# A change to a kernel

A Trainium2 kernel in Tile. Each change is traced through the code before it is run; then its result is given, and at the end why.

## The inputs

From the reference program:

~~~python
D_MODEL = 1024
BATCH = 1
SEQ = 256
DEPTH = 2
HGRN_HEADS = 8
HGRN_EXPAND = 128
HGRN_VDIM = 128
HGRN_KEY_WIDTH = HGRN_HEADS * HGRN_EXPAND
HGRN_VAL_WIDTH = HGRN_HEADS * HGRN_VDIM
HGRN_SCALE = HGRN_EXPAND ** -0.5
CHUNK = 64
F_MIN = 1e-6
CONV_CH = D_MODEL
CONV_K = 3
D_FF = 2816
N_EXPERTS = 8
TOP_K = 2
EPS = 1e-6
N_DENSE = (DEPTH + 1) // 2
N_MOE = DEPTH // 2
IN_SPLITS = (HGRN_KEY_WIDTH, HGRN_KEY_WIDTH, HGRN_VAL_WIDTH, HGRN_VAL_WIDTH,
             CONV_CH, CONV_CH, CONV_CH, D_MODEL, D_MODEL)
IN_WIDTH = sum(IN_SPLITS)
kernel_name = "hgrn2_shortconv_gated_merge_moe"
_drawn_inputs = setup_inputs
def setup_inputs(seed: int = 0) -> dict:
    key = jax.random.key(seed)
    ks = jax.random.split(key, 20)
    nrm = lambda k, shape, fan_in: jax.random.normal(k, shape, jnp.float32) * (fan_in ** -0.5)
    gain = lambda k, shape: 1.0 + 0.05 * jax.random.normal(k, shape, jnp.float32)
    return {
        "x": jax.random.normal(ks[0], (BATCH, SEQ, D_MODEL), jnp.float32),
        "w_in": nrm(ks[1], (DEPTH, D_MODEL, IN_WIDTH), D_MODEL),
        "lower_bounds": 0.1 * jax.random.normal(ks[2], (DEPTH, HGRN_KEY_WIDTH), jnp.float32),
        "hgrn_norm_w": gain(ks[3], (DEPTH, HGRN_VDIM)),
        "conv_w": nrm(ks[4], (DEPTH, CONV_K, CONV_CH), CONV_K),
        "w_proj_hgrn": nrm(ks[5], (DEPTH, HGRN_VAL_WIDTH, D_MODEL), HGRN_VAL_WIDTH),
        "w_proj_conv": nrm(ks[6], (DEPTH, CONV_CH, D_MODEL), CONV_CH),
        "w_out": nrm(ks[7], (DEPTH, D_MODEL, D_MODEL), D_MODEL),
        "norm_mix": gain(ks[8], (DEPTH, D_MODEL)),
        "norm_ffn": gain(ks[9], (DEPTH, D_MODEL)),
        "dense_w1": nrm(ks[10], (N_DENSE, D_MODEL, D_FF), D_MODEL),
        "dense_w3": nrm(ks[11], (N_DENSE, D_MODEL, D_FF), D_MODEL),
        "dense_w2": nrm(ks[12], (N_DENSE, D_FF, D_MODEL), D_FF),
        "router_w": nrm(ks[13], (N_MOE, D_MODEL, N_EXPERTS), D_MODEL),
        "expert_w1": nrm(ks[14], (N_MOE, N_EXPERTS, D_MODEL, D_FF), D_MODEL),
        "expert_w3": nrm(ks[15], (N_MOE, N_EXPERTS, D_MODEL, D_FF), D_MODEL),
        "expert_w2": nrm(ks[16], (N_MOE, N_EXPERTS, D_FF, D_MODEL), D_FF),
        "final_norm": gain(ks[17], (D_MODEL,)),
    }
def setup_inputs(seed=0):
    import zlib
    import numpy as np
    out = dict(_drawn_inputs(seed))
    spreads = {}
    factors = {'lower_bounds': 4.987}
    for name, (base, spread) in spreads.items():
        noise = np.random.default_rng([zlib.crc32(name.encode()), seed]).standard_normal(out[name].shape)
        drawn = base * np.exp(spread * noise) if base else spread * noise
        out[name] = __import__('jax').numpy.asarray(drawn.astype(out[name].dtype))
    for name, factor in factors.items():
        out[name] = (out[name] * factor).astype(out[name].dtype)
    return out
~~~

## The kernel

This version passes the check below. Parts that the changes do not touch are left out, as marked.

~~~python
from contextlib import ExitStack
import concourse.bass as bass
import concourse.tile as tile
from concourse import mybir
from concourse._compat import with_exitstack
from concourse.masks import make_identity
F32 = mybir.dt.float32
F32R = mybir.dt.float32r
I32 = mybir.dt.int32
AF = mybir.ActivationFunctionType
ALU = mybir.AluOpType
AX = mybir.AxisListType
D = 1024
KT = D // 128
S = 256
TT = S // 128
H = 8
NL = 2
FF = 2816
NE = 8
EPS = 1e-6
F_MIN = 1e-6
QSCALE = 128 ** -0.5
FCH = [(c, min(512, FF - c)) for c in range(0, FF, 512)]
@with_exitstack
def trunk_kernel(ctx: ExitStack, tc: tile.TileContext, x, w_in, lower_bounds, hgrn_norm_w, conv_w,
# ... lines 27 to 29 left out
    PS = bass.MemoryType.PSUM
    consts = ctx.enter_context(tc.tile_pool(name="consts", bufs=1))
    raws = ctx.enter_context(tc.tile_pool(name="raws", bufs=4))
    his = ctx.enter_context(tc.tile_pool(name="his", bufs=3))
    los = ctx.enter_context(tc.tile_pool(name="los", bufs=2))
    big = ctx.enter_context(tc.tile_pool(name="big", bufs=1))
    small = ctx.enter_context(tc.tile_pool(name="small", bufs=2))
    psum = ctx.enter_context(tc.tile_pool(name="psum", bufs=2, space=PS))
    def bc_row(ap1d, n):
        return bass.AP(tensor=ap1d.tensor, offset=ap1d.offset, ap=[[0, 128], [1, n]])
    def split(src, hi, lo):
        nc.scalar.activation(hi, src, AF.Copy)
        nc.vector.tensor_tensor(lo, src, hi.bitcast(F32), op=ALU.subtract)
    ring = {"raw": [None], "lo": [None], "n": {"raw": 0, "lo": 0}}
    def from_ring(kind, pool, shape, dt):
        slots_ = ring[kind]
        tag = slots_[ring["n"][kind] % len(slots_)]
        ring["n"][kind] += 1
        if tag is None:
            return pool.tile(shape, dt, tag=kind, name="w" + kind)
        return big.tile(shape, dt, tag=tag, name="w" + kind)
    def wload(src2d, k0, nk, c0, ncol):
        ap = src2d[k0 * 128:(k0 + nk) * 128, c0:c0 + ncol].rearrange("(k p) c -> p k c", p=128)
        r = from_ring("raw", raws, [128, nk, ncol], F32)
        nc.sync.dma_start(r, ap)
        hi = his.tile([128, nk, ncol], F32R, tag="hi", name="whi")
        lo = from_ring("lo", los, [128, nk, ncol], F32R)
        split(r, hi, lo)
        return hi, lo
    beside = []
    def tick():
        while beside:
            try:
                next(beside[0])
                return
            except StopIteration:
                beside.pop(0)
    def flush(left=0):
        while len(beside) > left:
            tick()
    def mm_cols(src2d, c0, ncol, hh, hl):
        nct = ncol // 128
        ps = psum.tile([128, nct, S], F32, tag="mm", name="psb")
        nh = (KT * ncol + 2047) // 2048
        per = KT // nh
        for half in range(nh):
            wh, wl = wload(src2d, half * per, per, c0, ncol)
            for k in range(per):
                kt = half * per + k
                for ct in range(nct):
                    cs = slice(ct * 128, ct * 128 + 128)
                    first = kt == 0 and ct % 2 == 0
                    last = kt == KT - 1
                    o = ps[:, ct, :]
                    nc.tensor.matmul(o, wh[:, k, cs], hh[:, kt, :], start=first, stop=False,
                                     skip_group_check=True)
                    nc.tensor.matmul(o, wh[:, k, cs], hl[:, kt, :], start=False, stop=False,
                                     skip_group_check=True)
                    nc.tensor.matmul(o, wl[:, k, cs], hh[:, kt, :], start=False, stop=last,
                                     skip_group_check=True)
            tick()
        return ps
    def mm_toks(src2d, c0, hh, hl):
        ps = psum.tile([128, TT, 512], F32, tag="mm", name="psa")
        for half in range(2):
            wh, wl = wload(src2d, half * 4, 4, c0, 512)
            for k in range(4):
                kt = half * 4 + k
                for t in range(TT):
                    ts = slice(t * 128, t * 128 + 128)
                    o = ps[:, t, :]
                    nc.tensor.matmul(o, hh[:, kt, ts], wh[:, k, :], start=kt == 0, stop=False)
                    nc.tensor.matmul(o, hh[:, kt, ts], wl[:, k, :], start=False, stop=False)
                    nc.tensor.matmul(o, hl[:, kt, ts], wh[:, k, :], start=False, stop=kt == KT - 1)
            tick()
        return ps
    xt = consts.tile([128, TT, D], F32, name="xt")
    xsrc = x[0].rearrange("(t p) d -> p t d", p=128)
    prow = consts.tile([104, 128], F32, name="prow")
    nc.sync.dma_start(xt[:, 0, :], xsrc[:, 0, :])
    nc.sync.dma_start(xt[:, 1, :], xsrc[:, 1, :])
    LB, CONV, MIX, FFN_, FIN = 0, 16, 64, 80, 96
# ... lines 112 to 116 left out
    ident = consts.tile([128, 128], F32, name="ident")
    make_identity(nc, ident)
    mhalf = consts.tile([128, 2 * H], F32, name="mhalf")
    nc.vector.memset(mhalf, -0.5)
    msq = consts.tile([128, 2, TT], F32, name="msq")
    rstd = consts.tile([128, TT], F32, name="rstd")
    def square(t, dh, junk):
        cs = slice(dh * 512, dh * 512 + 512)
        nc.scalar.activation(junk[:, t, cs], xt[:, t, cs], AF.Square, scale=1.0 / 32,
                             accum_out=msq[:, dh, t:t + 1])
    def make_rstd():
        nc.vector.scalar_tensor_tensor(rstd, msq[:, 0, :], EPS, msq[:, 1, :], op0=ALU.add, op1=ALU.add)
        nc.gpsimd.tensor_tensor(rstd, rstd, mhalf[:, 0:TT], op=ALU.pow)
    def big8(tag, shape, dt=F32):
        return big.tile(shape, dt, tag=tag, name=tag)
    def normed(h):
        make_rstd()
        nc.vector.tensor_scalar(h[:, 0, :], xt[:, 0, :], rstd[:, 0:1], None, op0=ALU.mult)
        nc.scalar.activation(h[:, 1, :], xt[:, 1, :], AF.Copy, scale=rstd[:, 1:2])
    h0 = big8("tokA", [128, TT, D])
    for t in range(TT):
# ... lines 138 to 140 left out
    pcp = psum.tile([128, 512], F32, tag="o", name="pcp")
    nc.tensor.transpose(pcp[:, 0:104], prow, ident[0:104, 0:104])
    pcol = consts.tile([128, 104], F32, name="pcol")
    nc.vector.tensor_copy(pcol, pcp[:, 0:104])
    def to_cols(src, tags, w=None):
        hh, hl = (big8(tag, [128, KT, S], F32R) for tag in tags)
        for j in range(KT // 2):
            ps = psum.tile([128, 2, S], F32, tag="so"[j % 2], name="pst")
            for i in range(2):
                kt = 2 * j + i
                for t in range(TT):
                    nc.tensor.transpose(ps[:, i, t * 128:t * 128 + 128],
                                        src[:, t, kt * 128:kt * 128 + 128], ident)
            if w is None:
                split(ps, hh[:, 2 * j:2 * j + 2, :], hl[:, 2 * j:2 * j + 2, :])
            else:
                for i in range(2):
                    kt = 2 * j + i
                    scaled_split(ps[:, i, :], pcol[:, w + kt:w + kt + 1], hh[:, kt, :], hl[:, kt, :])
        return hh, hl
    def scaled_split(src, wcol, hi, lo):
        nc.scalar.activation(hi, src, AF.Copy, scale=wcol)
        nc.vector.scalar_tensor_tensor(lo, src, wcol, hi.bitcast(F32), op0=ALU.mult, op1=ALU.subtract)
    mix0 = to_cols(h0, ("hlA", "hlB"), MIX)
    lb = consts.tile([128, NL, H], F32, name="lb")
    om = consts.tile([128, NL, H], F32, name="om")
    l0, l1 = pcol[:, 0:8], pcol[:, 8:16]
    sm = consts.tile([128, 6, H], F32, name="sm")
    mx, e0, e1, sinv, s0, s1 = (sm[:, i, :] for i in range(6))
# ... lines 170 to 175 left out
    nc.vector.tensor_tensor(s0, e0, sinv, op=ALU.mult)
    nc.vector.tensor_tensor(s1, e1, sinv, op=ALU.mult)
    nc.vector.tensor_tensor(lb[:, 0, :], s0, s0, op=ALU.subtract)
    nc.vector.tensor_tensor(lb[:, 1, :], s0, s1, op=ALU.add)
    nc.vector.tensor_tensor(lb[:, 1, :], lb[:, 1, :], s0, op=ALU.subtract)
    nc.vector.tensor_scalar(om, lb, -1.0, 1.0, op0=ALU.mult, op1=ALU.add)
    bmask = consts.tile([128, 16, 8], F32, name="bmask")
    nc.gpsimd.memset(bmask, 1.0)
    nc.gpsimd.affine_select(out=bmask, in_=bmask, pattern=[[-8, 16], [0, 8]], compare_op=ALU.is_ge,
                            fill=0.0, base=0, channel_multiplier=1)
    nc.gpsimd.affine_select(out=bmask, in_=bmask, pattern=[[8, 16], [1, 8]], compare_op=ALU.is_ge,
                            fill=0.0, base=0, channel_multiplier=-1)
    levels = [8, 16, 32, 64]
    masks = {}
    for m in levels:
        mk = consts.tile([128, 64 // m, m], F32, name=f"mask{m}")
        nc.gpsimd.memset(mk, 1.0)
        nc.gpsimd.affine_select(out=mk, in_=mk, pattern=[[-2 * m, 64 // m], [0, m]],
                                compare_op=ALU.is_ge, fill=0.0, base=0, channel_multiplier=1)
        nc.gpsimd.affine_select(out=mk, in_=mk, pattern=[[2 * m, 64 // m], [0, m]],
                                compare_op=ALU.is_ge, fill=0.0, base=m - 1, channel_multiplier=-1)
        masks[m] = mk
    def scores(fc, kk, qq, st):
        mul = lambda o, a, b: nc.vector.tensor_tensor(o, a, b, op=ALU.mult)
        rc = big8("bu", [128, 2, 1024])
        for g in range(2):
# ... lines 202 to 217 left out
            for t in range(TT):
                ts = slice(t * 128, t * 128 + 128)
                ps = psum.tile([128, 4, 128], F32, tag="s", name="psd")
# ... lines 221 to 231 left out
            for m in levels:
                nb = 64 // m
                for t in range(TT):
                    ps = psum.tile([128, 4, nb, m], F32, tag="s", name="psl")
                    qv = qq[g][:, :, t * 128:t * 128 + 128].rearrange("p h (b r) -> p h b r", r=2 * m)
                    for i in range(4):
                        nc.tensor.matmul(ps[:, i], kk[g][:, i, t * 128:t * 128 + 128],
                                         qv[:, i, :, m:2 * m], start=i == 0, stop=True,
                                         skip_group_check=True)
                    sv = st[g][t].rearrange("p h (b r) -> p h b r", r=2 * m)
                    for i in range(4):
                        nc.vector.copy_predicated(sv[:, i, :, m:2 * m], masks[m].bitcast(I32), ps[:, i])
                n2 = 1024 // (2 * m)
                tv, kv, qv = (a.rearrange("p (b r) -> p b r", r=2 * m) for a in (fl, kf, qf))
                ta, tb = tv[:, :, 0:1], tv[:, :, m:m + 1]
                mul(kv[:, :, 0:m], kv[:, :, 0:m], tb.to_broadcast([128, n2, m]))
# ... lines 248 to 251 left out
            ps = psum.tile([128, 4, 128], F32, tag="s", name="psx")
# ... lines 253 to 257 left out
    def readout(st, v, gw, on):
        oss = small.tile([128, TT * H], F32, tag="oss", name="oss")
        orr = small.tile([128, TT * H], F32, tag="orr", name="orr")
        for t in range(TT):
            for g in range(2):
                ps = psum.tile([128, 4, 128], F32, tag="o", name="pso")
# ... lines 264 to 280 left out
                nc.gpsimd.tensor_tensor(r, r, mhalf[:, 0:4], op=ALU.pow)
                yield
                for i in range(4):
                    hs = slice((g * 4 + i) * 128, (g * 4 + i) * 128 + 128)
                    nc.vector.scalar_tensor_tensor(on[:, t, hs], ps[:, i, :], orr[:, c0 + i:c0 + i + 1],
                                                   gw[:, t, hs], op0=ALU.mult, op1=ALU.mult)
    def mixer(l):
        wi = w_in[l]
        if l == 0:
            hh, hl = mix0
        else:
            h = big8("tokA", [128, TT, D])
            normed(h)
# ... lines 294 to 298 left out
        fc, kk, qq = ([a[:, g] for g in range(2)] for a in (fall, kall, qall))
# ... lines 300 to 314 left out
        st = [[big.tile([128, 4, 128], F32, tag=f"st{g}{p}", name="st") for p in range(3)]
# ... lines 316 to 325 left out
        hw = small.tile([128, 128], F32, tag="hw", name="hw", bufs=1)
# ... lines 327 to 332 left out
        sg = {}
# ... lines 334 to 338 left out
        on = big8("tokA", [128, TT, D])
        beside.append(readout(st, v, gw, on))
        bu = big8("bu", [128, KT, S])
# ... lines 342 to 358 left out
        for g in range(2):
            ps = mm_cols(wi, col(5, g), 512, hh, hl)
            gs = slice(g * 4, g * 4 + 4)
            nc.vector.tensor_tensor(cv[:, gs, :], cv[:, gs, :], ps, op=ALU.mult)
            split(cv[:, gs, :], ych[:, gs, :], ycl[:, gs, :])
        for g in range(2):
            ps = mm_cols(w_proj_conv[l], g * 512, 512, ych, ycl)
            gs = slice(g * 4, g * 4 + 4)
            nc.vector.tensor_tensor(sg[8][:, gs, :], sg[8][:, gs, :], ps, op=ALU.mult)
        flush()
        oh, ol = to_cols(on, ("hlA", "hlB"))
        mh, ml = (big8(tag, [128, KT, S], F32R) for tag in ("hlC", "hlD"))
        for g in range(2):
            ps = mm_cols(w_proj_hgrn[l], g * 512, 512, oh, ol)
            gs = slice(g * 4, g * 4 + 4)
            nc.vector.tensor_tensor(sg[7][:, gs, :], sg[7][:, gs, :], ps, op=ALU.mult)
            nc.vector.tensor_tensor(sg[7][:, gs, :], sg[7][:, gs, :], sg[8][:, gs, :], op=ALU.add)
            split(sg[7][:, gs, :], mh[:, gs, :], ml[:, gs, :])
        junk = big8("tokA", [128, TT, D])
        for g in range(2):
            ps = mm_toks(w_out[l], g * 512, mh, ml)
            cs = slice(g * 512, g * 512 + 512)
            for t in range(TT):
                nc.vector.tensor_tensor(xt[:, t, cs], xt[:, t, cs], ps[:, t, :], op=ALU.add)
                square(t, g, junk)
    def dense(l):
        h = big8("tokA", [128, TT, D])
        normed(h)
        hh, hl = to_cols(h, ("hlA", "hlB"), FFN_ + 8 * l)
        j = l // 2
        ys = [psum.tile([128, 512], F32, tag="o" if i < 2 else "s", name="y") for i in range(4)]
        pend = None
        def down(c0, n, ah, al):
            nt = n // 128
            parts = [(0, 512, 4), (512, 512, 4)] if n == 512 else [(0, 1024, nt)]
            for d0, dn, _ in parts:
                wh, wl = wload(dense_w2[j], c0 // 128, nt, d0, dn)
                for k in range(nt):
                    for t in range(TT):
                        ts = slice(t * 128, t * 128 + 128)
                        for dh in range(dn // 512):
                            o = ys[t * 2 + d0 // 512 + dh]
                            ds_ = slice(dh * 512, dh * 512 + 512)
                            first = c0 == 0 and k == 0
                            last = c0 + n == FF and k == nt - 1
                            nc.tensor.matmul(o, ah[:, k, ts], wh[:, k, ds_], start=first, stop=False)
                            nc.tensor.matmul(o, ah[:, k, ts], wl[:, k, ds_], start=False, stop=False)
                            nc.tensor.matmul(o, al[:, k, ts], wh[:, k, ds_], start=False, stop=last)
        for ci, (c0, n) in enumerate(FCH):
            nt = n // 128
            pa = mm_cols(dense_w1[j], c0, n, hh, hl)
            sa = big8(("fc", "kk")[ci % 2], [128, nt, S])
            nc.scalar.activation(sa, pa, AF.Silu)
            pb = mm_cols(dense_w3[j], c0, n, hh, hl)
            nc.vector.tensor_tensor(sa, sa, pb, op=ALU.mult)
            ah = big8(("qq", "v")[ci % 2], [128, nt, S], F32R)
            al = big8(("bu", "sg7")[ci % 2], [128, nt, S], F32R)
            split(sa, ah, al)
            if pend is not None:
                down(*pend)
            pend = (c0, n, ah, al)
        down(*pend)
        junk = big8("tokA", [128, TT, D])
        for t in range(TT):
            for dh in range(2):
                cs = slice(dh * 512, dh * 512 + 512)
                nc.vector.tensor_tensor(xt[:, t, cs], xt[:, t, cs], ys[t * 2 + dh], op=ALU.add)
                square(t, dh, junk)
    def moe(l):
# ... lines 428 to 430 left out
        hc = big8("tokB", [128, KT, S])
        for jj in range(KT // 2):
            ps = psum.tile([128, 2, S], F32, tag="so"[jj % 2], name="pst")
            for i in range(2):
                kt = 2 * jj + i
                for t in range(TT):
                    nc.tensor.transpose(ps[:, i, t * 128:t * 128 + 128],
                                        h[:, t, kt * 128:kt * 128 + 128], ident)
            for i in range(2):
                kt = 2 * jj + i
                w = FFN_ + 8 * l + kt
                if i == 0:
                    nc.scalar.activation(hc[:, kt, :], ps[:, i, :], AF.Copy, scale=pcol[:, w:w + 1])
                else:
                    nc.vector.tensor_scalar(hc[:, kt, :], ps[:, i, :], pcol[:, w:w + 1], None, op0=ALU.mult)
        hh, hl = (big8(tag, [128, TT, D], F32R) for tag in ("hlA", "hlB"))
        split(h, hh, hl)
        ring["raw"] = [None] * 4 + ["hlC", "hlD"]
        ring["lo"] = [None] * 2 + ["tokB"]
        ring["n"] = {"raw": 0, "lo": 0}
        rw = consts.tile([128, KT, NE], F32, name="rw")
        nc.gpsimd.dma_start(rw, router_w[j].rearrange("(k p) e -> p k e", p=128))
        pl = psum.tile([128, TT, NE], F32, tag="o", name="pl")
        for t in range(TT):
            for kt in range(KT):
                nc.tensor.matmul(pl[:, t, :], hc[:, kt, t * 128:t * 128 + 128], rw[:, kt, :],
                                 start=kt == 0 and t == 0, stop=kt == KT - 1, skip_group_check=True)
        lg = consts.tile([128, TT, NE], F32, name="lg")
        nc.vector.tensor_copy(lg, pl)
        lt = consts.tile([128, NE, NE], F32, name="lt")
        nc.gpsimd.memset(lt, 1.0)
        nc.gpsimd.affine_select(out=lt, in_=lt, pattern=[[1, NE], [-1, NE]], compare_op=ALU.is_ge,
                                fill=0.0, base=-1, channel_multiplier=0)
        rank = consts.tile([128, TT, NE], F32, name="rank")
        gt = consts.tile([128, NE, NE], F32, name="gt")
        eq = consts.tile([128, NE, NE], F32, name="eq")
        for t in range(TT):
            a = lg[:, t, None, :].to_broadcast([128, NE, NE])
            b = lg[:, t, :, None].to_broadcast([128, NE, NE])
            nc.vector.tensor_tensor(gt, a, b, op=ALU.is_gt)
            nc.vector.tensor_tensor(eq, a, b, op=ALU.is_equal)
            nc.vector.tensor_tensor(eq, eq, lt, op=ALU.mult)
            nc.vector.tensor_tensor(gt, gt, eq, op=ALU.add)
            nc.vector.tensor_reduce(rank[:, t, :], gt, axis=AX.X, op=ALU.add)
        s1 = consts.tile([128, TT, NE], F32, name="sel1")
        s2 = consts.tile([128, TT, NE], F32, name="sel2")
        nc.vector.tensor_scalar(s1, rank, 0.0, None, op0=ALU.is_equal)
        nc.vector.tensor_scalar(s2, rank, 1.0, None, op0=ALU.is_equal)
        sel = consts.tile([128, TT, NE], F32, name="sel")
        nc.vector.tensor_tensor(sel, s1, s2, op=ALU.add)
        tmp = consts.tile([128, TT, NE], F32, name="rtmp")
        top = consts.tile([128, 2, TT], F32, name="top")
        for i, s in enumerate((s1, s2)):
            nc.vector.tensor_tensor(tmp, lg, s, op=ALU.mult)
            nc.vector.tensor_reduce(top[:, i, :], tmp, axis=AX.X, op=ALU.add)
        mx2 = consts.tile([128, TT], F32, name="mx2")
        nc.vector.tensor_tensor(mx2, top[:, 0, :], top[:, 1, :], op=ALU.max)
        for i in range(2):
            nc.vector.tensor_tensor(top[:, i, :], top[:, i, :], mx2, op=ALU.subtract)
        nc.scalar.activation(top, top, AF.Exp)
        nc.vector.tensor_tensor(mx2, top[:, 0, :], top[:, 1, :], op=ALU.add)
        nc.vector.reciprocal(mx2, mx2)
        for i in range(2):
            nc.vector.tensor_tensor(top[:, i, :], top[:, i, :], mx2, op=ALU.mult)
        gates = consts.tile([128, TT, NE], F32, name="gates")
        for t in range(TT):
            nc.vector.tensor_scalar(gates[:, t, :], s1[:, t, :], top[:, 0, t:t + 1], None, op0=ALU.mult)
            nc.vector.scalar_tensor_tensor(gates[:, t, :], s2[:, t, :], top[:, 1, t:t + 1], gates[:, t, :],
                                           op0=ALU.mult, op1=ALU.add)
        up = consts.tile([128, 128], F32, name="up")
        nc.gpsimd.memset(up, 1.0)
        nc.gpsimd.affine_select(out=up, in_=up, pattern=[[1, 128]], compare_op=ALU.is_ge, fill=0.0,
                                base=-1, channel_multiplier=-1)
        ones = consts.tile([128, 128], F32, name="ones")
        nc.gpsimd.memset(ones, 1.0)
        pp = psum.tile([128, 3, NE], F32, tag="o", name="pp")
        nc.tensor.matmul(pp[:, 0, :], up, sel[:, 0, :], start=True, stop=True, skip_group_check=True)
        nc.tensor.matmul(pp[:, 1, :], ones, sel[:, 0, :], start=False, stop=False, skip_group_check=True)
        nc.tensor.matmul(pp[:, 1, :], up, sel[:, 1, :], start=False, stop=True, skip_group_check=True)
        nc.tensor.matmul(pp[:, 2, :], ones, sel[:, 0, :], start=False, stop=False, skip_group_check=True)
        nc.tensor.matmul(pp[:, 2, :], ones, sel[:, 1, :], start=False, stop=True, skip_group_check=True)
        posm = consts.tile([128, TT, NE], F32, name="posm")
        nc.vector.scalar_tensor_tensor(posm, pp[:, 0:2, :], 1.0, sel, op0=ALU.add, op1=ALU.mult)
        nc.vector.tensor_scalar(posm, posm, -1.0, None, op0=ALU.add)
        cnt = consts.tile([128, 1], F32, name="cnt")
        nc.vector.tensor_reduce(cnt, pp[:, 2, :], axis=AX.X, op=ALU.max)
        cnti = consts.tile([128, 1], I32, name="cnti")
        nc.vector.tensor_copy(cnti, cnt)
        iota = consts.tile([128, 128], F32, name="iota")
        nc.gpsimd.iota(iota, pattern=[[1, 128]], base=0, channel_multiplier=0,
                       allow_small_or_imprecise_dtypes=True)
        def slots(base):
            P = [big8(f"sg{7 + t}", [128, NE, 128], F32R) for t in range(TT)]
            for t in range(TT):
                for e in range(NE):
                    nc.vector.tensor_scalar(P[t][:, e, :], iota, float(base), posm[:, t, e:e + 1],
                                            op0=ALU.add, op1=ALU.is_equal)
            PT = big8("v", [128, NE, S], F32R)
            for e2 in range(NE // 2):
                ps = psum.tile([128, 2, S], F32, tag="s", name="ppt")
                for i in range(2):
                    for t in range(TT):
                        nc.tensor.transpose(ps[:, i, t * 128:t * 128 + 128],
                                            P[t][:, 2 * e2 + i, :].bitcast(F32), ident)
                nc.scalar.activation(PT[:, 2 * e2:2 * e2 + 2, :], ps, AF.Copy)
            def gather(e2):
                xh = big8(("bu", "kk")[e2 % 2], [128, KT, 256], F32R)
                xl = big8(("fc", "qq")[e2 % 2], [128, KT, 256], F32R)
                for jj in range(KT // 2):
                    ps = psum.tile([128, 2, 256], F32, tag="s", name="pg")
                    for i in range(2):
                        dsl = slice((2 * jj + i) * 128, (2 * jj + i) * 128 + 128)
                        n = 0
                        for t in range(TT):
                            for part in (hh, hl):
                                nc.tensor.matmul(ps[:, i, :], part[:, t, dsl], P[t][:, 2 * e2:2 * e2 + 2, :],
                                                 start=n == 0 and i == 0, stop=n == 3, skip_group_check=True)
                                n += 1
                    for i in range(2):
                        kt = 2 * jj + i
                        w = FFN_ + 8 * l + kt
                        scaled_split(ps[:, i, :], pcol[:, w:w + 1], xh[:, kt, :], xl[:, kt, :])
                return xh, xl
            def up_proj(src, c0, n, o, xh, xl, es):
                nh = (KT * n + 2047) // 2048
                per = KT // nh
                for half in range(nh):
                    wh, wl = wload(src, half * per, per, c0, n)
                    for k in range(per):
                        kt = half * per + k
                        nc.tensor.matmul(o, xh[:, kt, es], wh[:, k, :], start=kt == 0, stop=False)
                        nc.tensor.matmul(o, xh[:, kt, es], wl[:, k, :], start=False, stop=False)
                        nc.tensor.matmul(o, xl[:, kt, es], wh[:, k, :], start=False, stop=kt == KT - 1)
            def down(e, c0, n, ah, al, ys):
                nt = n // 128
                for d0, dn in ([(0, 512), (512, 512)] if n == 512 else [(0, 1024)]):
                    wh, wl = wload(expert_w2[j, e], c0 // 128, nt, d0, dn)
                    for k in range(nt):
                        for dh in range(dn // 512):
                            o = ys[d0 // 512 + dh]
                            ds_ = slice(dh * 512, dh * 512 + 512)
                            first = c0 == 0 and k == 0
                            last = c0 + n == FF and k == nt - 1
                            nc.tensor.matmul(o, ah[:, k, :], wh[:, k, ds_], start=first, stop=False)
                            nc.tensor.matmul(o, ah[:, k, :], wl[:, k, ds_], start=False, stop=False)
                            nc.tensor.matmul(o, al[:, k, :], wh[:, k, ds_], start=False, stop=last)
                if c0 + n == FF:
                    yhl = big8("tokA", [128, 2, D], F32R)
                    yh, yl = yhl[:, 0], yhl[:, 1]
                    for dh in range(2):
                        cs = slice(dh * 512, dh * 512 + 512)
                        split(ys[dh], yh[:, cs], yl[:, cs])
                        for t in range(TT):
                            ps = psum.tile([128, 512], F32, tag="s", name="psc")
                            pt = PT[:, e, t * 128:t * 128 + 128]
                            nc.tensor.matmul(ps, pt, yh[:, cs], start=True, stop=False)
                            nc.tensor.matmul(ps, pt, yl[:, cs], start=False, stop=True)
                            nc.vector.scalar_tensor_tensor(xt[:, t, cs], ps, gates[:, t, e:e + 1],
                                                           xt[:, t, cs], op0=ALU.mult, op1=ALU.add)
            pend = None
            nxt = gather(0)
            for e in range(NE):
                if e % 2 == 0:
                    xh, xl = nxt
                es = slice((e % 2) * 128, (e % 2) * 128 + 128)
                ys = [psum.tile([128, 512], F32, tag="o", name="ye") for _ in range(2)]
                for ci, (c0, n) in enumerate(FCH):
                    nt = n // 128
                    ab = psum.tile([128, 2, 512], F32, tag="mm", name="ab")
                    up_proj(expert_w1[j, e], c0, n, ab[:, 0, 0:n], xh, xl, es)
                    sa = big.tile([128, n], F32, tag=f"st{ci % 2}0", name="sae")
                    nc.scalar.activation(sa, ab[:, 0, 0:n], AF.Silu)
                    up_proj(expert_w3[j, e], c0, n, ab[:, 1, 0:n], xh, xl, es)
                    nc.vector.tensor_tensor(sa, sa, ab[:, 1, 0:n], op=ALU.mult)
                    if e % 2 == 1 and e + 1 < NE and ci == 2:
                        nxt = gather(e // 2 + 1)
                    if pend is not None:
                        down(*pend)
                    ps = psum.tile([128, nt, 128], F32, tag="s", name="pta")
                    for k in range(nt):
                        nc.tensor.transpose(ps[:, k, :], sa[:, k * 128:k * 128 + 128], ident)
                    ah = big.tile([128, nt, 128], F32R, tag=f"st{ci % 2}1", name="ahe")
                    al = big.tile([128, nt, 128], F32R, tag=f"st{ci % 2}2", name="ale")
                    split(ps, ah, al)
                    pend = (e, c0, n, ah, al, ys)
            down(*pend)
        slots(0)
        n_max = nc.values_load(cnti[0:1, 0:1], min_val=0, max_val=S)
        with tc.If(n_max > 128):
            slots(128)
# ... lines 621 to 640 left out
_INS = ['x', 'w_in', 'lower_bounds', 'hgrn_norm_w', 'conv_w', 'w_proj_hgrn', 'w_proj_conv', 'w_out',
        'norm_mix', 'norm_ffn', 'dense_w1', 'dense_w3', 'dense_w2', 'router_w', 'expert_w1',
        'expert_w3', 'expert_w2', 'final_norm']
_OUTS = [((1, 256, 1024), 'float32')]
def kernel(**inputs):
# ... lines 646 to 652 left out
    for name in _INS:
        a = _np.ascontiguousarray(inputs[name])
        arrays[f"in_{name}_dram"] = a
        args.append(nc.dram_tensor(f"in_{name}_dram", a.shape, _mybir.dt.from_np(a.dtype), kind="ExternalInput").ap())
    for i, (shape, dtype) in enumerate(_OUTS):
        dt = _mybir.dt.from_np(_np.dtype(dtype))
        args.append(nc.dram_tensor(f"out_{i}_dram", shape, dt, kind="ExternalOutput").ap())
# ... lines 660 to 665 left out
~~~

## The check

Each version is built for the chip and then run in the instruction-level simulator with its race detector on. The run must end, and the outputs must be finite and agree with the reference within bounds. A version can fail by a data race, a semaphore race, a deadlock, NaN or inf, wrong values, a read of memory that it has not written, or a refusal by the build. The simulator fills memory that was never written with NaN and refuses most reads of bytes that still belong to an earlier tile. Tile gives a tile its slot at its first write; tiles of one tag take their slots in the order in which the code first writes them, while other ready work may be reordered; a deadlock over slots is found when the kernel is built.

## Change 1, to the kernel above

~~~diff
--- before.py
+++ after.py
@@ -40,11 +40,14 @@
     def split(src, hi, lo):
         nc.scalar.activation(hi, src, AF.Copy)
         nc.vector.tensor_tensor(lo, src, hi.bitcast(F32), op=ALU.subtract)
-    ring = {"raw": [None], "lo": [None], "n": {"raw": 0, "lo": 0}}
+    ring = {"raw": [None], "lo": [None], "once": [], "n": {"raw": 0, "lo": 0}, "fine": 0}
     def from_ring(kind, pool, shape, dt):
-        slots_ = ring[kind]
-        tag = slots_[ring["n"][kind] % len(slots_)]
-        ring["n"][kind] += 1
+        if kind == "raw" and ring["once"]:
+            tag = ring["once"].pop(0)
+        else:
+            slots_ = ring[kind]
+            tag = slots_[ring["n"][kind] % len(slots_)]
+            ring["n"][kind] += 1
         if tag is None:
             return pool.tile(shape, dt, tag=kind, name="w" + kind)
         return big.tile(shape, dt, tag=tag, name="w" + kind)
@@ -54,7 +57,12 @@
         nc.sync.dma_start(r, ap)
         hi = his.tile([128, nk, ncol], F32R, tag="hi", name="whi")
         lo = from_ring("lo", los, [128, nk, ncol], F32R)
-        split(r, hi, lo)
+        if ring["fine"]:
+            ring["fine"] -= 1
+            for k in range(0, nk, nk // 4):
+                split(r[:, k:k + nk // 4, :], hi[:, k:k + nk // 4, :], lo[:, k:k + nk // 4, :])
+        else:
+            split(r, hi, lo)
         return hi, lo
     beside = []
     def tick():
@@ -130,6 +138,7 @@
     def big8(tag, shape, dt=F32):
         return big.tile(shape, dt, tag=tag, name=tag)
     def normed(h):
+        ring["fine"] = 4
         make_rstd()
         nc.vector.tensor_scalar(h[:, 0, :], xt[:, 0, :], rstd[:, 0:1], None, op0=ALU.mult)
         nc.scalar.activation(h[:, 1, :], xt[:, 1, :], AF.Copy, scale=rstd[:, 1:2])
@@ -179,6 +188,19 @@
     nc.vector.tensor_tensor(lb[:, 1, :], s0, s1, op=ALU.add)
     nc.vector.tensor_tensor(lb[:, 1, :], lb[:, 1, :], s0, op=ALU.subtract)
     nc.vector.tensor_scalar(om, lb, -1.0, 1.0, op0=ALU.mult, op1=ALU.add)
+    lt = consts.tile([128, NE, NE], F32, name="lt")
+    nc.gpsimd.memset(lt, 1.0)
+    nc.gpsimd.affine_select(out=lt, in_=lt, pattern=[[1, NE], [-1, NE]], compare_op=ALU.is_ge,
+                            fill=0.0, base=-1, channel_multiplier=0)
+    up = consts.tile([128, 128], F32, name="up")
+    nc.gpsimd.memset(up, 1.0)
+    nc.gpsimd.affine_select(out=up, in_=up, pattern=[[1, 128]], compare_op=ALU.is_ge, fill=0.0,
+                            base=-1, channel_multiplier=-1)
+    ones = consts.tile([128, 128], F32, name="ones")
+    nc.gpsimd.memset(ones, 1.0)
+    iota = consts.tile([128, 128], F32, name="iota")
+    nc.gpsimd.iota(iota, pattern=[[1, 128]], base=0, channel_multiplier=0,
+                   allow_small_or_imprecise_dtypes=True)
     bmask = consts.tile([128, 16, 8], F32, name="bmask")
     nc.gpsimd.memset(bmask, 1.0)
     nc.gpsimd.affine_select(out=bmask, in_=bmask, pattern=[[-8, 16], [0, 8]], compare_op=ALU.is_ge,
@@ -187,7 +209,7 @@
                             fill=0.0, base=0, channel_multiplier=-1)
     levels = [8, 16, 32, 64]
     masks = {}
-    for m in levels:
+    for m in levels[:2]:
         mk = consts.tile([128, 64 // m, m], F32, name=f"mask{m}")
         nc.gpsimd.memset(mk, 1.0)
         nc.gpsimd.affine_select(out=mk, in_=mk, pattern=[[-2 * m, 64 // m], [0, m]],
@@ -234,11 +256,20 @@
                 for t in range(TT):
                     ps = psum.tile([128, 4, nb, m], F32, tag="s", name="psl")
                     qv = qq[g][:, :, t * 128:t * 128 + 128].rearrange("p h (b r) -> p h b r", r=2 * m)
+                    sv = st[g][t].rearrange("p h (b r) -> p h b r", r=2 * m)
+                    if m >= 32:
+                        for b in range(nb):
+                            rows = slice(2 * m * b, 2 * m * b + m)
+                            for i in range(4):
+                                nc.tensor.matmul(ps[rows, i, b, :], kk[g][:, i, t * 128 + 2 * m * b:t * 128 + 2 * m * b + m],
+                                                 qv[:, i, b, m:2 * m], start=i == 0, stop=True,
+                                                 skip_group_check=True)
+                            nc.scalar.activation(sv[rows, :, b, m:2 * m], ps[rows, :, b, :], AF.Copy)
+                        continue
                     for i in range(4):
                         nc.tensor.matmul(ps[:, i], kk[g][:, i, t * 128:t * 128 + 128],
                                          qv[:, i, :, m:2 * m], start=i == 0, stop=True,
                                          skip_group_check=True)
-                    sv = st[g][t].rearrange("p h (b r) -> p h b r", r=2 * m)
                     for i in range(4):
                         nc.vector.copy_predicated(sv[:, i, :, m:2 * m], masks[m].bitcast(I32), ps[:, i])
                 n2 = 1024 // (2 * m)
@@ -284,6 +315,33 @@
                     hs = slice((g * 4 + i) * 128, (g * 4 + i) * 128 + 128)
                     nc.vector.scalar_tensor_tensor(on[:, t, hs], ps[:, i, :], orr[:, c0 + i:c0 + i + 1],
                                                    gw[:, t, hs], op0=ALU.mult, op1=ALU.mult)
+    moe_ps = {}
+    def route(l, half):
+        if half == 0:
+            rw = consts.tile([128, KT, NE], F32, name="rw")
+            nc.gpsimd.dma_start(rw, router_w[l // 2].rearrange("(k p) e -> p k e", p=128))
+            w = FFN_ + 8 * l
+            nc.vector.tensor_tensor(rw, rw, pcol[:, w:w + KT, None].to_broadcast([128, KT, NE]), op=ALU.mult)
+            moe_ps["rw"] = rw
+            moe_ps["hc"] = big8("tokB", [128, KT, S])
+            moe_ps["pl"] = psum.tile([128, TT, NE], F32, tag="o", name="pl")
+        rw, hc, pl = moe_ps["rw"], moe_ps["hc"], moe_ps["pl"]
+        for jj in range(half * 2, half * 2 + 2):
+            ps = psum.tile([128, 2, S], F32, tag="s", name="pst")
+            for i in range(2):
+                kt = 2 * jj + i
+                for t in range(TT):
+                    nc.tensor.transpose(ps[:, i, t * 128:t * 128 + 128],
+                                        xt[:, t, kt * 128:kt * 128 + 128], ident)
+            if jj % 2 == 0:
+                nc.scalar.activation(hc[:, 2 * jj:2 * jj + 2, :], ps, AF.Copy)
+            else:
+                nc.vector.tensor_copy(hc[:, 2 * jj:2 * jj + 2, :], ps)
+        yield
+        for kt in range(half * 4, half * 4 + 4):
+            for t in range(TT):
+                nc.tensor.matmul(pl[:, t, :], hc[:, kt, t * 128:t * 128 + 128], rw[:, kt, :],
+                                 start=kt == 0 and t == 0, stop=kt == KT - 1, skip_group_check=True)
     def mixer(l):
         wi = w_in[l]
         if l == 0:
@@ -365,15 +423,17 @@
             ps = mm_cols(w_proj_conv[l], g * 512, 512, ych, ycl)
             gs = slice(g * 4, g * 4 + 4)
             nc.vector.tensor_tensor(sg[8][:, gs, :], sg[8][:, gs, :], ps, op=ALU.mult)
-        flush()
-        oh, ol = to_cols(on, ("hlA", "hlB"))
+            if g == 0:
+                flush()
+                oh, ol = to_cols(on, ("hlA", "hlB"))
         mh, ml = (big8(tag, [128, KT, S], F32R) for tag in ("hlC", "hlD"))
         for g in range(2):
             ps = mm_cols(w_proj_hgrn[l], g * 512, 512, oh, ol)
-            gs = slice(g * 4, g * 4 + 4)
-            nc.vector.tensor_tensor(sg[7][:, gs, :], sg[7][:, gs, :], ps, op=ALU.mult)
-            nc.vector.tensor_tensor(sg[7][:, gs, :], sg[7][:, gs, :], sg[8][:, gs, :], op=ALU.add)
-            split(sg[7][:, gs, :], mh[:, gs, :], ml[:, gs, :])
+            for i in range(2):
+                gs = slice(g * 4 + i * 2, g * 4 + i * 2 + 2)
+                nc.vector.tensor_tensor(sg[7][:, gs, :], sg[7][:, gs, :], ps[:, i * 2:i * 2 + 2, :], op=ALU.mult)
+                nc.vector.tensor_tensor(sg[7][:, gs, :], sg[7][:, gs, :], sg[8][:, gs, :], op=ALU.add)
+                split(sg[7][:, gs, :], mh[:, gs, :], ml[:, gs, :])
         junk = big8("tokA", [128, TT, D])
         for g in range(2):
             ps = mm_toks(w_out[l], g * 512, mh, ml)
@@ -381,6 +441,9 @@
             for t in range(TT):
                 nc.vector.tensor_tensor(xt[:, t, cs], xt[:, t, cs], ps[:, t, :], op=ALU.add)
                 square(t, g, junk)
+            if l % 2 == 1:
+                beside.append(route(l, g))
+        flush()
     def dense(l):
         h = big8("tokA", [128, TT, D])
         normed(h)
@@ -428,81 +491,26 @@
         j = l // 2
         h = big8("tokA", [128, TT, D])
         normed(h)
-        hc = big8("tokB", [128, KT, S])
-        for jj in range(KT // 2):
-            ps = psum.tile([128, 2, S], F32, tag="so"[jj % 2], name="pst")
-            for i in range(2):
-                kt = 2 * jj + i
-                for t in range(TT):
-                    nc.tensor.transpose(ps[:, i, t * 128:t * 128 + 128],
-                                        h[:, t, kt * 128:kt * 128 + 128], ident)
-            for i in range(2):
-                kt = 2 * jj + i
-                w = FFN_ + 8 * l + kt
-                if i == 0:
-                    nc.scalar.activation(hc[:, kt, :], ps[:, i, :], AF.Copy, scale=pcol[:, w:w + 1])
-                else:
-                    nc.vector.tensor_scalar(hc[:, kt, :], ps[:, i, :], pcol[:, w:w + 1], None, op0=ALU.mult)
-        hh, hl = (big8(tag, [128, TT, D], F32R) for tag in ("hlA", "hlB"))
-        split(h, hh, hl)
+        ring["once"] = ["fc", "qq", "v"]
         ring["raw"] = [None] * 4 + ["hlC", "hlD"]
         ring["lo"] = [None] * 2 + ["tokB"]
         ring["n"] = {"raw": 0, "lo": 0}
-        rw = consts.tile([128, KT, NE], F32, name="rw")
-        nc.gpsimd.dma_start(rw, router_w[j].rearrange("(k p) e -> p k e", p=128))
-        pl = psum.tile([128, TT, NE], F32, tag="o", name="pl")
-        for t in range(TT):
-            for kt in range(KT):
-                nc.tensor.matmul(pl[:, t, :], hc[:, kt, t * 128:t * 128 + 128], rw[:, kt, :],
-                                 start=kt == 0 and t == 0, stop=kt == KT - 1, skip_group_check=True)
         lg = consts.tile([128, TT, NE], F32, name="lg")
-        nc.vector.tensor_copy(lg, pl)
-        lt = consts.tile([128, NE, NE], F32, name="lt")
-        nc.gpsimd.memset(lt, 1.0)
-        nc.gpsimd.affine_select(out=lt, in_=lt, pattern=[[1, NE], [-1, NE]], compare_op=ALU.is_ge,
-                                fill=0.0, base=-1, channel_multiplier=0)
+        nc.vector.tensor_tensor(lg, moe_ps["pl"], rstd[:, :, None].to_broadcast([128, TT, NE]), op=ALU.mult)
         rank = consts.tile([128, TT, NE], F32, name="rank")
-        gt = consts.tile([128, NE, NE], F32, name="gt")
-        eq = consts.tile([128, NE, NE], F32, name="eq")
-        for t in range(TT):
-            a = lg[:, t, None, :].to_broadcast([128, NE, NE])
-            b = lg[:, t, :, None].to_broadcast([128, NE, NE])
-            nc.vector.tensor_tensor(gt, a, b, op=ALU.is_gt)
-            nc.vector.tensor_tensor(eq, a, b, op=ALU.is_equal)
-            nc.vector.tensor_tensor(eq, eq, lt, op=ALU.mult)
-            nc.vector.tensor_tensor(gt, gt, eq, op=ALU.add)
-            nc.vector.tensor_reduce(rank[:, t, :], gt, axis=AX.X, op=ALU.add)
+        gt = consts.tile([128, TT, NE, NE], F32, name="gt")
+        eq = consts.tile([128, TT, NE, NE], F32, name="eq")
+        a = lg[:, :, None, :].to_broadcast([128, TT, NE, NE])
+        b = lg[:, :, :, None].to_broadcast([128, TT, NE, NE])
+        nc.vector.tensor_tensor(gt, a, b, op=ALU.is_gt)
+        nc.vector.tensor_tensor(eq, a, b, op=ALU.is_equal)
+        nc.vector.tensor_tensor(eq, eq, lt[:, None].to_broadcast([128, TT, NE, NE]), op=ALU.mult)
+        nc.vector.tensor_tensor(gt, gt, eq, op=ALU.add)
+        nc.vector.tensor_reduce(rank, gt, axis=AX.X, op=ALU.add)
         s1 = consts.tile([128, TT, NE], F32, name="sel1")
         s2 = consts.tile([128, TT, NE], F32, name="sel2")
-        nc.vector.tensor_scalar(s1, rank, 0.0, None, op0=ALU.is_equal)
-        nc.vector.tensor_scalar(s2, rank, 1.0, None, op0=ALU.is_equal)
         sel = consts.tile([128, TT, NE], F32, name="sel")
-        nc.vector.tensor_tensor(sel, s1, s2, op=ALU.add)
-        tmp = consts.tile([128, TT, NE], F32, name="rtmp")
-        top = consts.tile([128, 2, TT], F32, name="top")
-        for i, s in enumerate((s1, s2)):
-            nc.vector.tensor_tensor(tmp, lg, s, op=ALU.mult)
-            nc.vector.tensor_reduce(top[:, i, :], tmp, axis=AX.X, op=ALU.add)
-        mx2 = consts.tile([128, TT], F32, name="mx2")
-        nc.vector.tensor_tensor(mx2, top[:, 0, :], top[:, 1, :], op=ALU.max)
-        for i in range(2):
-            nc.vector.tensor_tensor(top[:, i, :], top[:, i, :], mx2, op=ALU.subtract)
-        nc.scalar.activation(top, top, AF.Exp)
-        nc.vector.tensor_tensor(mx2, top[:, 0, :], top[:, 1, :], op=ALU.add)
-        nc.vector.reciprocal(mx2, mx2)
-        for i in range(2):
-            nc.vector.tensor_tensor(top[:, i, :], top[:, i, :], mx2, op=ALU.mult)
-        gates = consts.tile([128, TT, NE], F32, name="gates")
-        for t in range(TT):
-            nc.vector.tensor_scalar(gates[:, t, :], s1[:, t, :], top[:, 0, t:t + 1], None, op0=ALU.mult)
-            nc.vector.scalar_tensor_tensor(gates[:, t, :], s2[:, t, :], top[:, 1, t:t + 1], gates[:, t, :],
-                                           op0=ALU.mult, op1=ALU.add)
-        up = consts.tile([128, 128], F32, name="up")
-        nc.gpsimd.memset(up, 1.0)
-        nc.gpsimd.affine_select(out=up, in_=up, pattern=[[1, 128]], compare_op=ALU.is_ge, fill=0.0,
-                                base=-1, channel_multiplier=-1)
-        ones = consts.tile([128, 128], F32, name="ones")
-        nc.gpsimd.memset(ones, 1.0)
+        nc.vector.tensor_scalar(sel, rank, 2.0, None, op0=ALU.is_lt)
         pp = psum.tile([128, 3, NE], F32, tag="o", name="pp")
         nc.tensor.matmul(pp[:, 0, :], up, sel[:, 0, :], start=True, stop=True, skip_group_check=True)
         nc.tensor.matmul(pp[:, 1, :], ones, sel[:, 0, :], start=False, stop=False, skip_group_check=True)
@@ -512,32 +520,59 @@
         posm = consts.tile([128, TT, NE], F32, name="posm")
         nc.vector.scalar_tensor_tensor(posm, pp[:, 0:2, :], 1.0, sel, op0=ALU.add, op1=ALU.mult)
         nc.vector.tensor_scalar(posm, posm, -1.0, None, op0=ALU.add)
+        hh, hl = (big8(tag, [128, TT, D], F32R) for tag in ("hlA", "hlB"))
+        for t in range(TT):
+            split(h[:, t, :], hh[:, t, :], hl[:, t, :])
         cnt = consts.tile([128, 1], F32, name="cnt")
-        nc.vector.tensor_reduce(cnt, pp[:, 2, :], axis=AX.X, op=ALU.max)
         cnti = consts.tile([128, 1], I32, name="cnti")
-        nc.vector.tensor_copy(cnti, cnt)
-        iota = consts.tile([128, 128], F32, name="iota")
-        nc.gpsimd.iota(iota, pattern=[[1, 128]], base=0, channel_multiplier=0,
-                       allow_small_or_imprecise_dtypes=True)
+        tmp = consts.tile([128, TT, NE], F32, name="rtmp")
+        top = consts.tile([128, 2, TT], F32, name="top")
+        mx2 = consts.tile([128, TT], F32, name="mx2")
+        gates = consts.tile([128, TT, NE], F32, name="gates")
+        def make_gates():
+            for i, s in enumerate((s1, s2)):
+                nc.vector.tensor_tensor(tmp, lg, s, op=ALU.mult)
+                nc.vector.tensor_reduce(top[:, i, :], tmp, axis=AX.X, op=ALU.add)
+            nc.vector.tensor_tensor(mx2, top[:, 0, :], top[:, 1, :], op=ALU.max)
+            for i in range(2):
+                nc.vector.tensor_tensor(top[:, i, :], top[:, i, :], mx2, op=ALU.subtract)
+            nc.scalar.activation(top, top, AF.Exp)
+            nc.vector.tensor_tensor(mx2, top[:, 0, :], top[:, 1, :], op=ALU.add)
+            nc.vector.reciprocal(mx2, mx2)
+            for i in range(2):
+                nc.vector.tensor_tensor(top[:, i, :], top[:, i, :], mx2, op=ALU.mult)
+            for t in range(TT):
+                nc.vector.tensor_scalar(gates[:, t, :], s1[:, t, :], top[:, 0, t:t + 1], None, op0=ALU.mult)
+                nc.vector.scalar_tensor_tensor(gates[:, t, :], s2[:, t, :], top[:, 1, t:t + 1], gates[:, t, :],
+                                               op0=ALU.mult, op1=ALU.add)
+        def late():
+            nc.vector.tensor_scalar(s1, rank, 0.0, None, op0=ALU.is_equal)
+            nc.vector.tensor_scalar(s2, rank, 1.0, None, op0=ALU.is_equal)
+            make_gates()
+            nc.vector.tensor_reduce(cnt, pp[:, 2, :], axis=AX.X, op=ALU.max)
+            nc.vector.tensor_copy(cnti, cnt)
         def slots(base):
             P = [big8(f"sg{7 + t}", [128, NE, 128], F32R) for t in range(TT)]
-            for t in range(TT):
-                for e in range(NE):
-                    nc.vector.tensor_scalar(P[t][:, e, :], iota, float(base), posm[:, t, e:e + 1],
-                                            op0=ALU.add, op1=ALU.is_equal)
-            PT = big8("v", [128, NE, S], F32R)
-            for e2 in range(NE // 2):
-                ps = psum.tile([128, 2, S], F32, tag="s", name="ppt")
-                for i in range(2):
-                    for t in range(TT):
-                        nc.tensor.transpose(ps[:, i, t * 128:t * 128 + 128],
-                                            P[t][:, 2 * e2 + i, :].bitcast(F32), ident)
-                nc.scalar.activation(PT[:, 2 * e2:2 * e2 + 2, :], ps, AF.Copy)
+            def hot(e2):
+                for t in range(TT):
+                    for e in (2 * e2, 2 * e2 + 1):
+                        nc.vector.tensor_scalar(P[t][:, e, :], iota, float(base), posm[:, t, e:e + 1],
+                                                op0=ALU.add, op1=ALU.is_equal)
+            def hot_t():
+                PT = big8("v", [128, NE, S], F32R)
+                for e2 in range(NE // 2):
+                    ps = psum.tile([128, 2, S], F32, tag="s", name="ppt")
+                    for i in range(2):
+                        for t in range(TT):
+                            nc.tensor.transpose(ps[:, i, t * 128:t * 128 + 128],
+                                                P[t][:, 2 * e2 + i, :].bitcast(F32), ident)
+                    nc.scalar.activation(PT[:, 2 * e2:2 * e2 + 2, :], ps, AF.Copy)
+                return PT
             def gather(e2):
                 xh = big8(("bu", "kk")[e2 % 2], [128, KT, 256], F32R)
                 xl = big8(("fc", "qq")[e2 % 2], [128, KT, 256], F32R)
                 for jj in range(KT // 2):
-                    ps = psum.tile([128, 2, 256], F32, tag="s", name="pg")
+                    ps = psum.tile([128, 2, 256], F32, tag="so"[jj % 2] if e2 == 0 else "s", name="pg")
                     for i in range(2):
                         dsl = slice((2 * jj + i) * 128, (2 * jj + i) * 128 + 128)
                         n = 0
@@ -561,7 +596,7 @@
                         nc.tensor.matmul(o, xh[:, kt, es], wh[:, k, :], start=kt == 0, stop=False)
                         nc.tensor.matmul(o, xh[:, kt, es], wl[:, k, :], start=False, stop=False)
                         nc.tensor.matmul(o, xl[:, kt, es], wh[:, k, :], start=False, stop=kt == KT - 1)
-            def down(e, c0, n, ah, al, ys):
+            def down(e, c0, n, ah, al, ys, PT):
                 nt = n // 128
                 for d0, dn in ([(0, 512), (512, 512)] if n == 512 else [(0, 1024)]):
                     wh, wl = wload(expert_w2[j, e], c0 // 128, nt, d0, dn)
@@ -588,6 +623,8 @@
                             nc.vector.scalar_tensor_tensor(xt[:, t, cs], ps, gates[:, t, e:e + 1],
                                                            xt[:, t, cs], op0=ALU.mult, op1=ALU.add)
             pend = None
+            PT = None
+            hot(0)
             nxt = gather(0)
             for e in range(NE):
                 if e % 2 == 0:
@@ -602,6 +639,13 @@
                     nc.scalar.activation(sa, ab[:, 0, 0:n], AF.Silu)
                     up_proj(expert_w3[j, e], c0, n, ab[:, 1, 0:n], xh, xl, es)
                     nc.vector.tensor_tensor(sa, sa, ab[:, 1, 0:n], op=ALU.mult)
+                    if e == 0 and ci == 0:
+                        for e2 in range(1, NE // 2):
+                            hot(e2)
+                        if base == 0:
+                            late()
+                    if e == 0 and ci == 3:
+                        PT = hot_t()
                     if e % 2 == 1 and e + 1 < NE and ci == 2:
                         nxt = gather(e // 2 + 1)
                     if pend is not None:
@@ -612,7 +656,7 @@
                     ah = big.tile([128, nt, 128], F32R, tag=f"st{ci % 2}1", name="ahe")
                     al = big.tile([128, nt, 128], F32R, tag=f"st{ci % 2}2", name="ale")
                     split(ps, ah, al)
-                    pend = (e, c0, n, ah, al, ys)
+                    pend = (e, c0, n, ah, al, ys, PT)
             down(*pend)
         slots(0)
         n_max = nc.values_load(cnti[0:1, 0:1], min_val=0, max_val=S)
~~~

### Trace

1. The hunks, in order.
- `ring` gains `once` and `fine`. A raw tile takes its tag from `once` while that list is non-empty.
- `wload` splits in four pieces while `fine` is non-zero, and `normed` sets `fine` to 4.
- `lt`, `up`, `ones` and `iota` move from `moe` to the prologue (consts).
- Masks are built only for m = 8 and 16.
- `scores`: for m = 32 and 64, block matmuls go into row ranges of `psl` ("s"), with a ScalarE copy into `st`.
- `route` is new: `rw`, `hc` ("tokB"), `pl` ("o"), `pst` ("s").
- `mixer`: `flush` and `to_cols(on)` come after g = 0, `sg[7]` is handled in pairs, `route` is appended to `beside`, and a final `flush` is added.
- `moe`: the router is reworked, `once = ["fc", "qq", "v"]` is set, `hh`/`hl` are split later, and `make_gates`/`late` are added.
- `slots`: `hot`, `hot_t`, "so" tags for the `gather(0)` PSUM tiles, `PT` carried in `pend`, and a new call order.

2. `fine`. The first four loads after `normed` have nk = 4 in both `dense` and `moe` (512 columns, `nh = (8*512+2047)//2048 = 2`, `per = 4`). The step nk // 4 is then 1, giving pieces k = 0..3 that cover the tile. If a load had nk = 8 the step would be 2, which also covers it. nk // 4 would be zero only for nk < 4. In `dense`, the loads of chunk 0 (w1 twice, w3 twice) use up the four. In `moe`, the same count is used by expert 0, chunk 0. This closes.

3. Moved constants. `lt`, `up`, `ones` and `iota` are each written by GpSimd in SBUF before any reader in program order, under the names the `moe` closure reads. `mask32` and `mask64` disappear, and the printed user `masks[m]` is reached only after the `continue` for m >= 32. Consts lose 256 B each for the two masks and gain 256 B each for `gt` and `eq`, so there is no net growth.

4. `scores`. For m = 32, nb = 2: b = 0 uses rows 0..31 and b = 1 uses rows 64..95. For m = 64, nb = 1: rows 0..63. Does a second `start=i == 0` in one bank destroy the first block? The Trainium skill's PSUM page states that the clear covers the bank on the quadrants written. Blocks 0 and 1 lie in quadrants 0 and 2, so they are independent. Within a block, i = 1..3 find cleared bits on disjoint columns and overwrite. The old mask kept p with `p - 2mb >= 0` and `2mb + m - 1 - p >= 0`, the same rows. The stationary columns `t*128 + 2mb` onward, m of them, map to exactly those rows. The ScalarE copy reads only written rows. Starts 0 and 64 are legal column-tile positions. This closes.

5. `route`. `rw` is loaded, then multiplied by the norm column. `pcol[:, w:w + KT, None]` is [128,8,1] broadcast over 8. `hc` holds the transposed, unnormalised `xt`. `lg` is `pl` times `rstd`, and per-token scaling commutes with the product. Half 0 runs during `mm_toks` for g = 1. It reads `xt` columns 0..511 (kt 0..3), already updated by g = 0, while g = 1 later writes 512..1023. Half 1 runs in the final `flush`, after g = 1's update. The only start is kt = 0, t = 0, which clears the bank. The other element columns overwrite first and then accumulate. The generator `route(l, 0)` is appended before `route(l, 1)` and `tick` always takes `beside[0]`, so `moe_ps` is filled first.

6. `mixer` order. `to_cols(on)` now writes "hlA"/"hlB" before the g = 1 load of `w_proj_conv`, whose `ych`/`ycl` are still live. Do those share "hlA"/"hlB"? Their allocation is left out. However, the passing loop writes `ych[:, gs, :]` for g = 0 and then reads `hh`, `hl` for g = 1, so `ych` likely does not sit in the slots of `hh`/`hl` (layer 1 fills `hh`/`hl` in left-out lines). `on` is complete because `flush()` precedes it. The pairwise `sg[7]` update covers 0..1, 2..3, 4..5 and 6..7.

7. Router arithmetic. `rank` below 2 equals `s1 + s2`, and `eq` times `lt` makes ranks distinct. `s1` and `s2` are written in `late()` before `make_gates` reads them. `gates` is first read in `down` at c0 + n == FF, six chunks after `late()`. `cnti` is written before `values_load`.

8. PSUM "o", two slots. The sequence is `pl`, `pp`, `pg` (jj = 1), `pg` (jj = 3), `ye`, `ye`. `pl` is released by `lg`. `pp` keeps a reader until `cnt` in `late()`. Does `pg` at jj = 3 need the slot of `pp`? The slot of jj = 1 frees after its `scaled_split`, and slots come from a free pool. `ye` is first written in `down` at ci = 1, after `late()` in code, and `late()` does not read `ye`. No cycle is shown here.

9. `PT`. `hot_t` runs at e = 0, ci = 3. The tuples with PT = None are those of ci = 0..2, and `PT` is read only for the ci = 5 tuple. `hot(0)` writes experts 0 and 1, the ones `gather(0)` reads. The rest are written at ci = 0, before `gather(1)` at e = 1, ci = 2.

10. `once`. Pool `big` has bufs=1, so each tag is one slot. Between `ring["once"] = ["fc", "qq", "v"]` and the expert loop, is there any `wload` that would consume an entry early? The router uses `rw` already loaded, and `hot(0)` and `gather(0)` load nothing. So the first pop happens in `up_proj(expert_w1[j, 0], 0, 512, ...)`, half 0, and its raw tile takes tag "fc".

11. Who owns "fc" then? `gather(0)` ran first: `xl = big8(("fc", "qq")[e2 % 2], ...)` with e2 = 0 gives "fc", written by `scaled_split`. The order of first writes in "fc" is therefore `xl`, then the raw tile `r`. `r` can take the slot only when `xl` is released, that is after every reader of `xl`.

12. The readers of `xl` are the third matmuls, `nc.tensor.matmul(o, xl[:, kt, es], wh[:, k, :], ...)`, for experts 0 and 1, all chunks. The very first has kt = 0, and its `wh` comes from `split(r...)` of this same load. The chain is: the DMA into `r` waits for the release of `xl`; the release waits for the matmul; the matmul waits for `wh`; `wh` waits for `r`. This is a closed cycle. Reordering ready work cannot break it, because no instruction in it is ready and first writes in a tag keep code order.

13. The other entries. The second load pops "qq", whose next owner is `gather(1)` at e = 1, and the third pops "v", next owned by `PT` at e = 0, ci = 3. Both earlier owners belong to the finished mixer or dense stage, so these two are free. "hlC", "hlD" and "tokB" in the rings are also past their last readers. Only "fc" collides with a live tile.

14. Weighing. Steps 2 to 9 leave no fault in values or memory. Step 12 is certain on every schedule, and it concerns slot allocation, so it is met when the kernel is built. The forecast is a deadlock over the slot of tag "fc", between the low half of the gathered tokens and the first expert weight tile.

Verdict before the run: it deadlocks (chance of passing: 3 in 100).

### Result

The version deadlocked.

~~~text
DeadlockException: Deadlock detected!
Tile wraw_7889 (needed by I-7890, InstDMACopy from kernel.py::57) is waiting for a slot of tag 'raw' of pool 'raws' (bufs=4); all of that tag's slots are held by wraw_7729, wraw_7796, wraw_7814, wraw_7834.
Tile wraw_7973 (needed by I-7974, InstDMACopy from kernel.py::57) is waiting for a slot of tag 'hlC' of pool 'big' (bufs=1); all of that tag's slots are held by wraw_7852.
Tile wraw_7992 (needed by I-7993, InstDMACopy from kernel.py::57) is waiting for a slot of tag 'hlD' of pool 'big' (bufs=1); all of that tag's slots are held by wraw_7871.
Tile wraw_7655 (needed by I-7656, InstDMACopy from kernel.py::57) is waiting for a slot of tag 'fc' of pool 'big' (bufs=1); all of that tag's slots are held by fc_7599.
If the tiles on a line above must be live at the same time, raise bufs= for their tag or give some of them another tag.
  line 704, in kernel: with _tile.TileContext(nc) as tc:
~~~

## Trying a fix

Steps 11 and 12 found it: `wraw_7655`, needed by I-7656, waits for tag 'fc' of pool 'big' (bufs=1), held by `fc_7599`, the gathered `xl`. The 'raw', 'hlC' and 'hlD' lines likely follow from it. The first borrowed tag must be one without a live tile: "kk".

~~~diff
--- before.py
+++ after.py
@@ -492,5 +492,5 @@
         h = big8("tokA", [128, TT, D])
         normed(h)
-        ring["once"] = ["fc", "qq", "v"]
+        ring["once"] = ["kk", "qq", "v"]
         ring["raw"] = [None] * 4 + ["hlC", "hlD"]
         ring["lo"] = [None] * 2 + ["tokB"]
~~~

Tag "kk" has its next owner in `gather(1)`, at e = 1, ci = 2, long after the first weight split has read the raw tile, so the cycle is gone. The raw tile and the gathered `xh` both take 2048 words per partition, so no space is added. The remaining risk is a second fault hidden by the deadlock, in `route`, the block scores or left-out users of "kk"; the trace makes that unlikely. Chance of passing: 91 in 100.

The patched version passed the check.

The pass confirms that the swap from "fc" to "kk" ends the deadlock and that nothing behind it fails the check; the patched version was not run on a chip. The patch cures the fault for the check. It keeps three borrowed tags and gives up no part of the change. A list of only "qq" and "v" would also avoid the collision, with one borrowed slot fewer; that list was not run.

## Why change 1 failed

The deciding rule is that a one-slot tag passes on in the order of first writes, and only after the earlier tile is released. It comes from the stated check and the message. Before the change there was no `once`, and the raw tiles came from `raws` or, in `moe`, from two tags that the gathered tokens do not use.

On a chip. The build stops while the instructions are being ordered, so no program exists and nothing reaches a chip.

The trace in hindsight. Step 12 decided it, with steps 10 and 11 supplying the empty stretch before the first load and the owner of the slot. Step 6 rested partly on left-out lines, for the tags of `ych` and `ycl`. Step 8's doubt about the two "o" slots, left at "No cycle is shown here", is settled: the patched version keeps those lines and is built without a deadlock. The block matmuls of step 4, the router of steps 5 and 7 and the `PT` order of step 9 also stand unchanged in the patched version. Step 13's claim that "qq" and "v" are free at the first loads is borne out as well, since the patched version still borrows both.

To carry over. When a tile is given a one-slot tag that other tiles use, list that tag's tiles in order of first write and check that no use of an earlier tile depends, directly or through other work, on the tile that waits for the slot.
